# A change to a kernel

A Trainium2 kernel in raw Bass. Each change is traced through the code before it is run; then its result is given, and at the end why.

## The inputs

From the reference program:

~~~python
D_MODEL = 1024
BATCH = 1
SEQ = 512
DEPTH = 2
N_MIXERS = 2
N_RET_LAYERS = (DEPTH + 1) // 2
N_CONV_LAYERS = DEPTH // 2
RET_HEADS = 4
RET_DK = 256
RET_DV = 512
RET_QK = RET_HEADS * RET_DK
RET_V = RET_HEADS * RET_DV
RET_IN = 2 * RET_QK + 2 * RET_V
RET_CHUNK = 128
ROPE_BASE = 10000.0
CONV_WIDTH = 31
MOE_GROUPS = 4
MOE_EXPERTS_PER_GROUP = 8
MOE_EXPERTS = MOE_GROUPS * MOE_EXPERTS_PER_GROUP
MOE_TOPK = 2
MOE_FF = 512
MOE_BLOCK = 128
NORM_EPS = 1e-6
kernel_name = "hybrid_retention_conformer_hmoe"
_drawn_inputs = setup_inputs
def setup_inputs(seed: int = 0) -> dict:
    key = jax.random.key(seed)
    ks = iter(jax.random.split(key, 32))
    D = D_MODEL
    f32 = jnp.float32
    def nrm(shape, scale):
        return jax.random.normal(next(ks), shape, f32) * scale
    x = jax.random.normal(next(ks), (BATCH, SEQ, D), f32)
    offs = jax.random.randint(next(ks), (BATCH, 1), 0, 1024, dtype=jnp.int32)
    positions = (jnp.arange(SEQ, dtype=jnp.int32)[None, :] + offs).astype(jnp.int32)
    return {
        "x": x,
        "positions": positions,
        "norm_mix_g": 1.0 + nrm((DEPTH, D), 0.01),
        "norm_ffn_g": 1.0 + nrm((DEPTH, D), 0.01),
        "ret_w_in": nrm((N_RET_LAYERS, D, RET_IN), D ** -0.5),
        "ret_head_g": 1.0 + nrm((N_RET_LAYERS, RET_V), 0.01),
        "ret_w_out": nrm((N_RET_LAYERS, RET_V, D), RET_V ** -0.5),
        "conv_w_pw1": nrm((N_CONV_LAYERS, D, 2 * D), D ** -0.5),
        "conv_b_pw1": nrm((N_CONV_LAYERS, 2 * D), 0.01),
        "conv_w_dw": nrm((N_CONV_LAYERS, CONV_WIDTH, D), CONV_WIDTH ** -0.5),
        "conv_b_dw": nrm((N_CONV_LAYERS, D), 0.01),
        "conv_ln_g": 1.0 + nrm((N_CONV_LAYERS, D), 0.01),
        "conv_ln_b": nrm((N_CONV_LAYERS, D), 0.01),
        "conv_w_pw2": nrm((N_CONV_LAYERS, D, D), D ** -0.5),
        "conv_b_pw2": nrm((N_CONV_LAYERS, D), 0.01),
        "moe_w_rg": nrm((DEPTH, D, MOE_GROUPS), D ** -0.5),
        "moe_b_rg": nrm((DEPTH, MOE_GROUPS), 0.01),
        "moe_w_re": nrm((DEPTH, D, MOE_EXPERTS), D ** -0.5),
        "moe_b_re": nrm((DEPTH, MOE_EXPERTS), 0.01),
        "moe_w_gate": nrm((DEPTH, MOE_EXPERTS, D, MOE_FF), D ** -0.5),
        "moe_w_up": nrm((DEPTH, MOE_EXPERTS, D, MOE_FF), D ** -0.5),
        "moe_w_down": nrm((DEPTH, MOE_EXPERTS, MOE_FF, D), MOE_FF ** -0.5),
        "final_norm_g": 1.0 + nrm((D,), 0.01),
    }
def setup_inputs(seed=0):
    import zlib
    import numpy as np
    out = dict(_drawn_inputs(seed))
    spreads = {}
    factors = {'ret_head_g': 12.794,
     'conv_b_pw1': 3.908,
     'conv_b_dw': 3.539,
     'conv_ln_g': 33.315,
     'conv_ln_b': 32.31,
     'conv_b_pw2': 21.432,
     'moe_b_rg': 15.118,
     'final_norm_g': 32.057,
     'norm_ffn_g': 5.572,
     'moe_b_re': 4.593}
    for name, (base, spread) in spreads.items():
        noise = np.random.default_rng([zlib.crc32(name.encode()), seed]).standard_normal(out[name].shape)
        drawn = base * np.exp(spread * noise) if base else spread * noise
        out[name] = jnp.asarray(drawn.astype(out[name].dtype))
    for name, factor in factors.items():
        out[name] = (out[name] * factor).astype(out[name].dtype)
    return out
~~~

## The kernel

This version passes the check below. Parts that the changes do not touch are left out, as marked.

~~~python
from contextlib import ExitStack
import numpy as np
import concourse.bass as bass
from concourse import mybir
ALU = mybir.AluOpType
ACT = mybir.ActivationFunctionType
F32 = mybir.dt.float32
F32R = mybir.dt.float32r
I32 = mybir.dt.int32
U32 = mybir.dt.uint32
AX = mybir.AxisListType.X
P = 128
S = 512
D = 1024
NT = S // P
KT = D // P
HEADS, DK, DV = 4, 256, 512
QK, RV = HEADS * DK, HEADS * DV
WIDTH = 31
PAD = WIDTH - 1
NG, NPG = 4, 8
NE = NG * NPG
FF = 512
NL = 2
EPS = 1e-6
BLK = 32
QW = D // 4
GRP = 8
NBLK = 72
BIG = 1.0e6
FAR = 1.0e30
SLOT = 4096
NSLOT = 6
NWT = 4
TILES = 8
C_ID, C_TRI, C_ONE, C_IOTA, C_MOD = 0, 128, 256, 384, 456
C_INV, C_QOFF, C_REV4, C_REV32, C_A = 584, 585, 586, 590, 622
C_EYE, NCONST = 630, 662
G_MIX, G_FFN, G_HEAD, B_PW1, B_DW, LN_G, LN_B, W_DW = 0, 16, 32, 48, 64, 72, 80, 88
G_ROWS = W_DW + KT * WIDTH
NPAR = G_ROWS + NL * KT
DEPTH = 3
LOOPED = NE // DEPTH * DEPTH
ROUNDS = 2
HELD = (15, 13)
DIAGS = 16
TWO_PI = 6.283185307179586
PI = 3.1415925
ROUND = 12582912.0
TURN = (6.28125, 0.0019350051879882812, 3.0199159819567e-07)
class Link:
    def __init__(self, eng, sem):
        self.eng, self.sem, self.n = eng, sem, 0
    def sent(self, ins):
        ins.then_inc(self.sem, 1)
        self.n = self.n + 1
    def wait(self):
        self.eng.wait_ge(self.sem, self.n)
    def done(self, ins):
        self.sent(ins)
        self.wait()
def program(nc, x_in, pos_in, const_in, decay_in, par_in, w_qk, w_v, w_g, w_out, w_pw1, w_pw2, b_pw2,
            w_router, b_router, w_gu0, w_gu1, w_down, g_final, tok_in, out):
    with ExitStack() as ctx:
        def sb(name, shape, dt=F32):
            return ctx.enter_context(nc.sbuf_tensor(name, shape, dt))
        def sem(name):
            return ctx.enter_context(nc.semaphore(name))
        def sems(name, n):
            return [sem(f"{name}{i}") for i in range(n)]
        def next_tensor():
            return -(-nc.sbuf_base // 32) * 32
        ps = ctx.enter_context(nc.psum_tensor("ps", [P, 8, 512], F32))
# ... lines 74 to 86 left out
        const = sb("const", [P, NCONST])
# ... lines 88 to 91 left out
        small = sb("small", [P, 64])
# ... lines 93 to 107 left out
        def over(name, shape, under, words):
            return nc.alloc_sbuf_tensor_at(name, shape, F32R, offset=under + 4 * words)
# ... lines 110 to 122 left out
        ident = const[:, C_ID:C_ID + P]
# ... lines 124 to 185 left out
        hThi_ready, hTlo_ready, oTlo_ready = sem("hThi_ready"), sem("hTlo_ready"), sem("oTlo_ready")
        combined = sem("combined")
# ... lines 188 to 190 left out
        rot_ready, sT_ready, on_ready, x_added = (
            sem(n) for n in ("rot_ready", "sT_ready", "on_ready", "x_added"))
# ... lines 193 to 202 left out
        def both(name):
            return sems(name, NL)
# ... lines 205 to 214 left out
        def expert_base(l, s):
            experts = len(range(s // 3, NE, DEPTH))
            return after_ret[s] + l * (16 * experts + in_conv[s])
# ... lines 218 to 221 left out
        def diagonal(c, n):
            return diag[:, c, n, :] if n < DIAGS else diag_more[:, (n - DIAGS) * KT + c, :]
        def tile_column(output, k):
            return (k % 4) * D + (k // 4) * 512 if output else k * 512
# ... lines 226 to 228 left out
        def _(sp):
            def load_slot(s, w):
                sp.dma_start(places[s], w).then_inc(slot_loaded[s], 16)
            qk_all, v_all, g_all, o_all = (w.rearrange("h p c -> (h p) c") for w in (w_qk, w_v, w_g, w_out))
            sp.dma_start(const[:, :], const_in).then_inc(const_loaded, 16)
            for i in range(NT):
                sp.dma_start(x[:, i, :], x_in[i * P:(i + 1) * P, :]).then_inc(x_loaded[i], 16)
# ... lines 236 to 245 left out
            with sp.Fori(1, HEADS) as h:
# ... lines 247 to 253 left out
                load_slot(3, o_all[bass.ds(h * P, P), :])
            def first_experts(l, tiles):
                sources = [(w_gu0, 0), (w_gu1, 0), (w_down, 0), (w_gu0, 1), (w_gu1, 1), (w_down, 1)]
                for s, (w, e) in enumerate(sources):
                    if s < 4:
                        sp.wait_ge(lo_ready, tiles[s])
                    elif s == 4:
                        sp.wait_ge(tile_used, NWT + tiles[4])
                    load_slot(s, w[l, e])
            first_experts(0, [ret_tiles - n * TILES for n in (3, 2, 1, 0, 0)])
            for l in range(NL):
# ... lines 265 to 306 left out
                if l == 0:
# ... lines 308 to 310 left out
                    split = ret_tiles + pw1_tiles
                    sp.wait_ge(lo_ready, split)
                    load_slot(3, w_gu0[1, 1])
                    sp.wait_ge(conv_mm, ROUNDS)
                    load_slot(2, w_down[1, 0])
                    sp.wait_ge(hTlo_ready, 3 * KT)
                    load_slot(6, w_gu0[1, 2])
                    load_slot(7, w_gu1[1, 2])
                    sp.wait_ge(lo_ready, split + TILES)
                    load_slot(0, w_gu0[1, 0])
                    sp.wait_ge(lo_ready, split + 2 * TILES)
                    load_slot(1, w_gu1[1, 0])
                    sp.wait_ge(tile_used, NWT + split + 2 * TILES)
                    load_slot(4, w_gu1[1, 1])
                    load_slot(5, w_down[1, 1])
# ... lines 326 to 331 left out
            def split_lo(n, place, s, at):
                pool.wait_ge(hi_ready, n + 1)
                nc.gpsimd.tensor_tensor(w_lo[:, place, :], ring[:, s, at:at + 512],
                                        w_hi[:, place, :].bitcast(F32), ALU.subtract).then_inc(lo_ready, 1)
# ... lines 336 to 363 left out
        def _(act):
            link = Link(act, act_link)
            def norm_roots(n, x_ready):
                for i in range(NT):
                    x_ready(i)
                    link.done(nc.scalar.activation(xn[:, i, :], x[:, i, :], ACT.Square, accum_out=ss[:, i:i + 1]))
                    nc.scalar.activation(rt[:, i:i + 1], ss[:, i:i + 1], ACT.Sqrt, bias=eps,
                                         scale=1.0 / D).then_inc(root_ready, 1)
            def split_hi(n, place, s, at):
                act.wait_ge(tile_used, n + 1)
                nc.scalar.copy(w_hi[:, place, :], ring[:, s, at:at + 512]).then_inc(hi_ready, 1)
            def norm_hi(n, m, gain, tiles=range(KT)):
                for k in tiles:
                    act.wait_ge(hT_mm, KT * n + k + 1)
                    nc.scalar.activation(hT_hi[:, k, :], ps[:, k, :], ACT.Copy,
                                         scale=par[:, gain + k:gain + k + 1]).then_inc(hThi_ready, 1)
            def turned_x(n):
                for k in range(0, KT, 2):
                    act.wait_ge(hT_mm, KT * n + k + 1)
                    nc.scalar.copy(hT[:, k, :], ps[:, k, :]).then_inc(hT_even, 1)
            def expert_norm(l):
                act.wait_ge(rstd_ready[l], 1)
                for i in range(NT):
                    nc.scalar.activation(xn[:, i, :], x[:, i, :], ACT.Copy, scale=rstd[:, i:i + 1]) \
                        .then_inc(xn_ready, 1)
            def expert_blocks(l):
                act.wait_ge(exp_arg[l], 1)
                nc.scalar.activation(group_exp, group_exp, ACT.Exp).then_inc(exp_ready[l], 1)
                act.wait_ge(exp_arg[l], 2)
                nc.scalar.activation(expert_exp, expert_exp, ACT.Exp).then_inc(exp_ready[l], 1)
                act.wait_ge(cum_ready[l], 1)
                total = act.value_load(cum[0:1, NE:NE + 1], min_val=NE, max_val=NBLK - 1)
                act.wait_ge(idx_ready[l], 1)
                with act.Fori(0, total) as t:
                    act.wait_ge(gu_mm[l], t + 1)
                    nc.scalar.activation(sg_e[:, :], ps[:, 2, 0:P], ACT.Silu).then_inc(silu_ready[l], 1)
                    act.wait_ge(y_mm[l], t + 1)
                    act.wait_ge(second_mm[l], t + 1)
                    nc.scalar.activation(y_hi[:, :], ps[:, 3, P:P + QW], ACT.Copy,
                                         scale=slots[:, bass.ds(t + NBLK, 1)]).then_inc(y_rounded[l], 1)
            act.dma_start(par[:, :], par_in).then_inc(par_loaded, 16)
            act.wait_ge(par_loaded, 16)
            norm_hi(0, 0, G_MIX, range(0, KT // 2))
            for h in range(HEADS):
                A, B = banks_of[h % 2]
                def split(s, first, last):
                    for k in range(first, last):
                        split_hi(4 * TILES * h + (s * TILES + k), k % NWT, s, tile_column(s == 3, k))
                act.wait_ge(slot_loaded[0], 16 * h + 16)
                split(0, 0, NWT // 2)
                if h == 0:
                    norm_hi(0, 0, G_MIX, range(KT // 2, KT))
                split(0, NWT // 2, NWT)
                if h == 0:
                    for i in range(NT):
                        act.wait_ge(x_loaded[i], 16)
                        link.sent(nc.scalar.activation(xn[:, i, :], x[:, i, :], ACT.Square,
                                                       accum_out=x_ss[:, i:i + 1]))
                    act.wait_ge(pad_zero, 1)
                    link.wait()
                    nc.scalar.activation(x_rt, x_ss, ACT.Sqrt, bias=eps, scale=1.0 / D).then_inc(x_root_ready, 1)
                split(0, NWT, TILES)
                if h == 0:
                    act.wait_ge(trig_arg, 2)
                    nc.scalar.activation(trig[:, :, :], trig[:, :, :], ACT.Sin).then_inc(trig_ready, 1)
                act.wait_ge(slot_loaded[1], 16 * h + 16)
                split(1, 0, TILES)
                act.wait_ge(slot_loaded[2], 16 * h + 16)
                split(2, 0, NWT)
                act.wait_ge(tile_used, 4 * TILES * h + (2 * TILES + NWT))
                if h == 0:
                    act.wait_ge(x_scale_ready, 1)
# ... lines 436 to 439 left out
                act.wait_ge(slot_loaded[3], 16 * h + 16)
                split(3, 0, NWT)
                act.wait_ge(tile_used, 4 * TILES * h + (3 * TILES + NWT))
                for i in range(NT):
                    nc.scalar.activation(sg[:, i, :], ps[:, A + i, :], ACT.Silu, scale=x_rstd[:, i:i + 1]) \
                        .then_inc(sg_ready, 1)
                for i in range(NT):
# ... lines 447 to 450 left out
                    nc.scalar.activation(rt[:, i:i + 1], ss[:, i:i + 1], ACT.Sqrt, bias=x_eps[:, i:i + 1],
                                         scale=1.0 / DV).then_inc(oroot_ready, 1)
                for f in range(NT):
                    act.wait_ge(tr_mm, 4 * h + (f + 1))
                    nc.scalar.activation(oT_hi[:, f, :], ps[:, A + f, :], ACT.Copy,
                                         scale=par[:, 4 * h + G_HEAD + f:4 * h + G_HEAD + f + 1]).then_inc(oT_ready, 1)
                split(3, NWT, TILES)
            turned_x(1)
            norm_roots(0, lambda i: act.wait_ge(x_added, 8 * HEADS + 8))
            expert_norm(0)
            expert_blocks(0)
            def split_conv(first, last):
                for n in range(first, last):
                    if n % TILES == 0:
                        s = n // TILES % 4
                        act.wait_ge(slot_loaded[s], expert_base(1, s) - in_conv[s] + (16 if n < pw1_tiles else 32))
                    split_hi(ret_tiles + n, n % NWT, n // TILES % 4, tile_column(False, n % TILES))
            split_conv(0, NWT)
            nc.scalar.activation(small[:, 40:41], small[:, 0:1], ACT.Sqrt)
            norm_roots(1, lambda i: act.wait_ge(combined, i + 1))
            norm_hi(2, 1, G_MIX + KT)
            split_conv(NWT, TILES)
            for j in range(4):
                split_conv((j + 1) * TILES, (j + 1) * TILES + NWT)
                act.wait_ge(tile_used, ret_tiles + (j + 1) * TILES + NWT)
                for c in (2 * j, 2 * j + 1):
                    if c >= 2:
                        act.wait_ge(u_ready, c - 1)
                    nc.scalar.activation(sig[:, c % 2, :], ps[:, 4 * (j % 2) + 2 + c % 2, :], ACT.Sigmoid,
                                         bias=par[:, B_PW1 + KT + c:B_PW1 + KT + c + 1]).then_inc(sig_ready, 1)
                if j < 3:
                    split_conv((j + 1) * TILES + NWT, (j + 2) * TILES)
            for first, n in ((0, 4), (4, 2)):
                act.wait_ge(conv_mm, first // 4 + 1)
# ... lines 485 to 490 left out
            act.wait_ge(var_mm, 1)
            nc.scalar.activation(ln_root, ps[:, 3, :], ACT.Sqrt, bias=eps, scale=1.0 / D).then_inc(lnroot_ready, 1)
            for k in range(KT):
                act.wait_ge(zn_ready, k + 1)
                nc.scalar.activation(z[:, k, :], z[:, k, :], ACT.Silu, bias=par[:, LN_B + k:LN_B + k + 1],
                                     scale=par[:, LN_G + k:LN_G + k + 1]).then_inc(zh_ready, 1)
                act.wait_ge(zh_ready, k + 1)
                nc.scalar.copy(hT_hi[:, k, :], z[:, k, :]).then_inc(hThi_ready, 1)
            split_conv(pw1_tiles + NWT, pw1_tiles + 2 * TILES)
            turned_x(3)
            norm_roots(2, lambda i: act.wait_ge(x2_added, NT + i + 1))
            expert_norm(1)
            expert_blocks(1)
            nc.scalar.activation(small[:, 40:41], small[:, 0:1], ACT.Sqrt)
            norm_roots(3, lambda i: act.wait_ge(combined, NT + i + 1))
        @block.tensor
        def _(pe):
            def turn_norm(n):
                for i in range(NT):
                    pe.wait_ge(xn_ready, 4 * (n - 1) + i + 1)
                    for k in range(KT):
                        last = nc.tensor.transpose(ps[:, k, i * P:(i + 1) * P], xn[:, i, k * P:(k + 1) * P], ident)
                        if i == NT - 1:
                            last.then_inc(hT_mm, 1)
            def turn_x(added, count):
                for k in range(KT):
                    for i in range(NT):
                        if k == 0:
                            pe.wait_ge(added, count - NT)
                        elif k == KT // 2:
                            pe.wait_ge(added, count - NT + i + 1)
                        last = nc.tensor.transpose(ps[:, k, i * P:(i + 1) * P], x[:, i, k * P:(k + 1) * P], ident)
                    last.then_inc(hT_mm, 1)
            def stay_awake(bank, times):
                for _ in range(times):
                    nc.tensor.matmul(ps[:, bank, :], ident, const[:, 0:512], start=True, stop=True)
            def three(at, lhs, rhs, start, stop):
                nc.tensor.matmul(at, lhs[0], rhs[0], start=start, stop=False)
                nc.tensor.matmul(at, lhs[0], rhs[1], start=False, stop=False)
                return nc.tensor.matmul(at, lhs[1], rhs[0], start=False, stop=stop)
            def product(number, bank, weights_stand, operand=None, begin=True, last=True, tiles=range(TILES),
                        split=None, turned=None, done=None):
                tokens = operand or (hT_hi, hT_lo)
                for k in tiles:
                    w = (w_hi[:, k % NWT, :], w_lo[:, k % NWT, :])
                    pe.wait_ge(lo_ready, number(k) + 1)
                    if split is not None:
                        pe.wait_ge(hThi_ready, split[0] + k + 1)
                        pe.wait_ge(hTlo_ready, split[0] + max(k + 1, split[1]))
                    if turned is not None:
                        pe.wait_ge(oT_ready, turned + (k + 1))
                        pe.wait_ge(oTlo_ready, turned + (k + 1))
                    row = k % 4 if operand else k
                    for m in range(4):
                        cols = slice(m * P, (m + 1) * P)
                        start, stop = begin and k == tiles[0], last and k == tiles[-1]
                        if weights_stand:
                            ins = three(ps[:, bank + m, :], [t[:, cols] for t in w], [t[:, row, :] for t in tokens],
                                        start, stop)
                        else:
                            ins = three(ps[:, bank + m, :], [t[:, row, cols] for t in tokens], w, start, stop)
                        if done is not None and k == tiles[-1] and m < 3:
                            ins.then_inc(done, 1)
                    ins.then_inc(tile_used, 1)
            def pick_rows(l, t):
                pe.wait_ge(rows_known[l], t + 1)
                if not (isinstance(t, int) and t == 0):
                    pe.wait_ge(staged[l], t)
                for i in range(NT):
                    for g in range(4):
                        last = nc.tensor.matmul(ps[32 * g:32 * g + 32, 0, 0:QW], block_rows[:, i, :],
                                                xn[:, i, g * QW:(g + 1) * QW],
                                                start=(i == 0), stop=(i == NT - 1), tile_position=(0, 32 * g))
                last.then_inc(pick_mm[l], 1)
            def route(l):
                for k in range(KT):
                    pe.wait_ge(hT_odd if k % 2 else hT_even, 4 * l + k // 2 + 1)
                    last = nc.tensor.matmul(ps[0:NG + NE, 0, :], wr[:, l, k, :], hT[:, k, :],
                                            start=(k == 0), stop=(k == KT - 1))
                last.then_inc(logitT_mm[l], 1)
                pe.wait_ge(logitT_ready[l], 1)
                for i in range(NT):
                    last = nc.tensor.transpose(ps[:, 1, i * 64:i * 64 + NG + NE], logitsT[:, i * P:(i + 1) * P],
                                               ident[0:NG + NE, 0:NG + NE])
                last.then_inc(logit_mm[l], 1)
                stay_awake(4, 6)
                pe.wait_ge(onehot_ready[l], 1)
                nc.tensor.matmul(ps[:, 5, 0:9 * NE], counting[:, 0, :], onehot_r[:, :], start=True, stop=False)
                for j in range(8):
                    last = nc.tensor.matmul(
                        ps[:, 5, (j + 1) * NE:9 * NE].rearrange("p (r e) -> p r e", e=NE), counting[:, 1, :],
                        onehot_r[:, j * NE:(j + 1) * NE].unsqueeze(1).to_broadcast([P, 8 - j, NE]),
                        start=False, stop=(j == 7))
                last.then_inc(rank_mm[l], 1)
                stay_awake(4, 4)
                for i in range(NT):
                    pe.wait_ge(xn_ready, 4 * (2 * l) + i + 1)
                pick_rows(l, 0)
                pe.wait_ge(spread_ready[l], 1)
                for j in range(8):
                    last = nc.tensor.matmul(ps[:, 7, 0:3 * NBLK].rearrange("p (q b) -> p q b", q=3), slot_hot_r[:, j, :],
                                            block_hot_r[:, :, j, :], start=(j == 0), stop=(j == 7))
                last.then_inc(idx_mm[l], 1)
            def put_rows(half, bank, done):
                for i in range(2):
                    cols = slice((2 * half + i) * P, (2 * half + i + 1) * P)
                    for n, part in enumerate((y_hi, y_lo)):
                        for g in range(4):
                            rows = slice(32 * g, 32 * g + 32)
                            last = nc.tensor.matmul(ps[:, bank + g, i * QW:(i + 1) * QW], slot_tok[rows, cols],
                                                    part[rows, :], start=(i == 0 and n == 0), stop=(i == 1 and n == 1),
                                                    tile_position=(32 * g, 0))
                last.then_inc(done, 1)
# ... lines 604 to 632 left out
            def experts(l):
                with pe.Fori(0, LOOPED // DEPTH) as turn:
                    for n in range(DEPTH):
                        slots = slots_of[n]
                        if n == 0:
                            first = pe.value_load(cum[0:1, bass.ds(DEPTH * turn, 1)], min_val=0, max_val=NBLK - 2)
                        else:
                            first = after
                        after = pe.value_load(cum[0:1, bass.ds(DEPTH * turn + (n + 1), 1)], min_val=1, max_val=NBLK - 1)
                        with pe.Fori(first, after) as t:
                            one_block(l, t, turn, *slots)
                for e in range(LOOPED, NE):
                    first = pe.value_load(cum[0:1, e:e + 1], min_val=0, max_val=NBLK - 2)
                    after = pe.value_load(cum[0:1, e + 1:e + 2], min_val=1, max_val=NBLK - 1)
                    with pe.Fori(first, after) as t:
                        one_block(l, t, e // DEPTH, *slots_of[e % DEPTH])
                total = pe.value_load(cum[0:1, NE:NE + 1], min_val=NE, max_val=NBLK - 1)
                pe.wait_ge(y_split[l], total + 1)
                pe.wait_ge(tok_hot[l], total + 1)
                pe.wait_ge(added[l], 4 * total + 4)
                put_rows(0, 0, first_mm[l])
                put_rows(1, 4, second_mm[l])
            pe.sem_inc(tile_used, NWT)
            pe.wait_ge(const_loaded, 16)
            for i in range(NT):
                pe.wait_ge(x_loaded[i], 16)
                for k in range(KT):
                    last = nc.tensor.transpose(ps[:, k, i * P:(i + 1) * P], x[:, i, k * P:(k + 1) * P], ident)
                    if i == NT - 1:
                        last.then_inc(hT_mm, 1)
            pe.wait_ge(hThi_ready, 1)
            pe.wait_ge(hTlo_ready, 1)
            stay_awake(0, 2)
            with pe.Fori(0, HEADS // 2) as pair:
                for odd in range(2):
                    h, A, B = 2 * pair + odd, *banks_of[odd]
                    def tile(s):
                        return lambda k: 4 * TILES * h + (s * TILES + k)
                    pe.wait_ge(x_added, 8 * h + 4)
                    product(tile(0), A, True, split=(0, 4))
                    pe.wait_ge(x_added, 8 * h + 8)
                    product(tile(1), B, False)
                    pe.wait_ge(rot_ready, 4 * h + 4)
                    product(tile(2), A, False, last=False, tiles=range(TILES // 2))
                    for j in range(NT):
                        pe.wait_ge(v_ready, 4 * h + (j + 1))
                        for d in range(2):
                            last = nc.tensor.matmul(ps[:, B + j, 0:S - j * P], kT[:, d, j * P:(j + 1) * P],
                                                    qT[:, d, j * P:S], start=(d == 0), stop=(d == 1))
                        last.then_inc(sc_mm, 1)
                    product(tile(2), A, False, begin=False, tiles=range(TILES // 2, TILES))
                    pe.wait_ge(sT_ready, 4 * h + 4)
                    for i in range(NT):
                        for j in range(i + 1):
                            last = nc.tensor.matmul(ps[:, B + i, :], sT[:, j, i * P:(i + 1) * P], v[:, j, :],
                                                    start=(j == 0), stop=(j == i))
                        last.then_inc(pv_mm, 1)
                    for i in range(NT):
# ... lines 691 to 693 left out
                        for f in range(NT):
                            last = nc.tensor.transpose(ps[:, A + f, i * P:(i + 1) * P], sg[:, i, f * P:(f + 1) * P],
                                                       ident)
                            if i == NT - 1:
                                last.then_inc(tr_mm, 1)
                    for n, at in enumerate((B, A)):
                        if n:
                            pe.wait_ge(oTlo_ready, 4 * h + 4)
                        product(tile(3), at, False, operand=(oT_hi, oT_lo), tiles=range(4 * n, 4 * n + 4),
                                turned=(4 * h if n == 0 else None))
            turn_x(x_added, 8 * HEADS + 8)
            route(0)
            experts(0)
            pe.wait_ge(combined, 2)
            stay_awake(0, 2)
            pe.wait_ge(combined, NT)
            turn_norm(2)
            pe.wait_ge(hThi_ready, KT + 1)
            pe.wait_ge(hTlo_ready, KT + 1)
            stay_awake(0, 2)
            for j in range(4):
                if j >= 2:
                    pe.wait_ge(u_ready, 2 * j - 2)
                product(lambda k: ret_tiles + j * TILES + k, 4 * (j % 2), True, split=(KT, 4))
            def square(r, c):
                return slice(32 * r, 32 * r + 32), slice(32 * c, 32 * c + 32)
            for m in range(ROUNDS):
                pe.wait_ge(u_ready, (6, 8)[m])
                for n in range(WIDTH - HELD[m]):
                    if n == 0 or n == DIAGS:
                        pe.wait_ge(diag_ready, KT if n == 0 else KT + 4)
                    for c in range(4):
                        for r in range(4):
                            rows, cols = square(r, c)
                            nc.tensor.matmul(ps[cols, 4 * m + r, :], diagonal(4 * m + c, n)[rows, :],
                                             uT[rows, 4 * m + c, HELD[m] + n:HELD[m] + n + S],
                                             start=(n == 0), stop=False, tile_position=(32 * r, 32 * c))
                pe.wait_ge(held_ready, 4 * m + 4)
                for c in range(4):
                    for r in range(4):
                        rows, cols = square(r, c)
                        last = nc.tensor.matmul(ps[cols, 4 * m + r, :], const[rows, C_EYE:C_EYE + BLK],
                                                held[m][rows, c, :], start=False, stop=True,
                                                tile_position=(32 * r, 32 * c))
                last.then_inc(conv_mm, 1)
# ... lines 739 to 750 left out
            for n in range(2):
                product(lambda k: ret_tiles + pw1_tiles + n * TILES + k, 4 * n, False, split=(2 * KT, 0),
                        done=pw2_mm)
            turn_x(x2_added, 2 * NT)
# ... lines 755 to 757 left out
        def _(dve):
            link = Link(dve, dve_link)
            V = nc.vector
            def scale_norm(n, tiles=range(NT)):
                for i in tiles:
                    dve.wait_ge(root_ready, 4 * (n - 1) + i + 1)
                    link.done(V.reciprocal(rstd[:, i:i + 1], rt[:, i:i + 1]))
                    if n < 4:
                        V.tensor_scalar(xn[:, i, :], x[:, i, :], rstd[:, i:i + 1], None, ALU.mult) \
                            .then_inc(xn_ready, 1)
                    else:
                        V.scalar_tensor_tensor(out=xn[:, i, :], in0=x[:, i, :], scalar=rstd[:, i:i + 1],
                                               in1=gfin[:, :], op0=ALU.mult, op1=ALU.mult).then_inc(xn_ready, 1)
            def turned_x(n):
                for k in range(1, KT, 2):
                    dve.wait_ge(hT_mm, KT * n + k + 1)
                    V.tensor_copy(hT[:, k, :], ps[:, k, :]).then_inc(hT_odd, 1)
            def expert_norm(l, n):
                dve.wait_ge(root_ready, 4 * (n - 1) + NT)
                V.reciprocal(rstd[:, :], rt[:, :]).then_inc(rstd_ready[l], 1)
            def norm_lo(n, m, gain):
                for k in range(KT):
                    dve.wait_ge(hThi_ready, KT * m + k + 1)
                    V.scalar_tensor_tensor(out=hT_lo[:, k, :], in0=ps[:, k, :], scalar=par[:, gain + k:gain + k + 1],
                                           in1=hT_hi[:, k, :].bitcast(F32), op0=ALU.mult, op1=ALU.subtract) \
                        .then_inc(hTlo_ready, 1)
            def first_max(l, scores, best, rev, n, oh, ready=None):
                shape = [P, NT, n]
                link.done(V.tensor_tensor(eq[:, :, 0:n], scores, best.unsqueeze(2).to_broadcast(shape), ALU.is_equal))
                link.done(V.tensor_tensor(eq[:, :, 0:n], eq[:, :, 0:n], rev.unsqueeze(1).to_broadcast(shape), ALU.mult))
                link.done(V.tensor_reduce(pick[:, :], eq[:, :, 0:n], AX, ALU.max))
                ins = V.tensor_tensor(oh, eq[:, :, 0:n], pick[:, :].unsqueeze(2).to_broadcast(shape), ALU.is_equal)
                if ready is None:
                    link.done(ins)
                else:
                    ins.then_inc(ready, 1)
            def know_rows(l, t):
                first = isinstance(t, int) and t == 0
                if not first:
                    dve.wait_ge(rows_known[l], t)
                    dve.wait_ge(pick_mm[l], t)
                dve.wait_ge(hot_step[l], 2 * t + 1)
                V.tensor_tensor(both_hot[:, :, :], const[:, C_MOD:C_MOD + BLK].unsqueeze(1).to_broadcast([P, 8, BLK]),
                                pos[:, :].unsqueeze(2).to_broadcast([P, 8, BLK]), ALU.is_equal) \
                    .then_inc(hot_step[l], 1)
                dve.wait_ge(hot_step[l], 2 * t + 2)
                V.tensor_tensor(block_rows[:, :, :], both_hot[:, 0:NT, :], both_hot[:, NT:2 * NT, :], ALU.add) \
                    .then_inc(rows_known[l], 1)
                V.tensor_scalar(pos[:, :], pos[:, :], -float(BLK), None, ALU.add).then_inc(hot_step[l], 1)
            def stage(l, t):
                if not (isinstance(t, int) and t == 0):
                    dve.wait_ge(hgT_ready[l], t)
                dve.wait_ge(pick_mm[l], t + 1)
                V.transpose(hg[:, :, :].rearrange("p k s -> p (k s)"), ps[:, 0, 0:QW]).then_inc(staged[l], 1)
            def turned_block(l, t):
                dve.wait_ge(staged[l], t + 1)
                V.tensor_tensor(hgT[:, :, :], hg[:, :, :],
                                par[:, G_ROWS + KT * l:G_ROWS + KT * (l + 1)].unsqueeze(2).to_broadcast([P, KT, BLK]),
                                ALU.mult).then_inc(hgT_ready[l], 1)
            def route(l):
# ... lines 818 to 876 left out
                V.scalar_tensor_tensor(out=pos[:, :], in0=base[:, :], scalar=float(BLK), in1=rank[:, :],
                                       op0=ALU.mult, op1=ALU.add).then_inc(hot_step[l], 1)
                know_rows(l, 0)
                link.done(V.tensor_copy(ranki[:, :], rank[:, :]))
                link.done(V.tensor_single_scalar(blki[:, :], ranki[:, :], 5, ALU.arith_shift_right))
# ... lines 882 to 884 left out
                link.done(V.tensor_tensor(block_hot[:, :, :],
                                          const[:, C_IOTA:C_IOTA + NBLK].unsqueeze(1).to_broadcast([P, 8, NBLK]),
                                          base[:, :].unsqueeze(2).to_broadcast([P, 8, NBLK]), ALU.is_equal))
                link.sent(V.tensor_tensor(slot_hot_r[:, :, :],
                                          const[:, C_MOD:C_MOD + P].unsqueeze(1).to_broadcast([P, 8, P]),
                                          rank[:, :].unsqueeze(2).to_broadcast([P, 8, P]), ALU.is_equal))
                stage(l, 0)
                link.sent(V.tensor_tensor(block_hot_r[:, 0], block_hot[:, :, :],
                                          coef[:, 0, :].unsqueeze(2).to_broadcast([P, 8, NBLK]), ALU.mult))
                turned_block(l, 0)
                link.done(V.tensor_tensor(block_hot_r[:, 1], block_hot[:, :, :],
                                          coef[:, 1, :].unsqueeze(2).to_broadcast([P, 8, NBLK]), ALU.mult))
                V.tensor_tensor(block_hot_r[:, 2], block_hot[:, :, :],
                                coef[:, 2, :].unsqueeze(2).to_broadcast([P, 8, NBLK]), ALU.mult) \
                    .then_inc(spread_ready[l], 1)
                know_rows(l, 1)
                dve.wait_ge(idx_mm[l], 1)
                link.done(V.tensor_copy(slots[:, NBLK:2 * NBLK], ps[:, 7, 2 * NBLK:3 * NBLK]))
                link.sent(V.tensor_tensor(slots[:, NBLK:2 * NBLK], slots[:, NBLK:2 * NBLK], ps[:, 7, NBLK:2 * NBLK],
                                          ALU.add))
                link.done(V.tensor_copy(slots[:, 0:NBLK], ps[:, 7, 0:NBLK]))
                V.sem_inc(idx_ready[l], 1)
                link.sent(V.tensor_scalar(y_hi[:, :], const[:, 0:QW], 0.0, None, ALU.mult))
                link.sent(V.tensor_scalar(y_lo[:, :], const[:, 0:QW], 0.0, None, ALU.mult))
                link.done(V.tensor_scalar(slot_tok[:, :], const[:, 0:S], 0.0, None, ALU.mult))
                V.sem_inc(y_split[l], 1)
                V.sem_inc(tok_hot[l], 1)
                V.sem_inc(added[l], 4)
            def add_tile(i, bank):
                return V.tensor_tensor(x[:, i, :].rearrange("p (g c) -> p g c", g=4),
                                       x[:, i, :].rearrange("p (g c) -> p g c", g=4),
                                       ps[:, bank:bank + 4, i % 2 * QW:(i % 2 + 1) * QW], ALU.add)
            def expert_blocks(l, n):
                total = dve.value_load(cum[0:1, NE:NE + 1], min_val=NE, max_val=NBLK - 1)
                with dve.Fori(0, total) as t:
                    dve.wait_ge(first_mm[l], t + 1)
                    add_tile(0, 4).then_inc(added[l], 1)
                    add_tile(1, 4).then_inc(added[l], 1)
                    dve.wait_ge(silu_ready[l], t + 1)
                    V.tensor_tensor(a_e[:, :], sg_e[:, :], ps[:, 2, P:2 * P], ALU.mult).then_inc(act_ready[l], 1)
                    dve.wait_ge(act_ready[l], t + 1)
                    V.transpose(aT_e[:, :], a_e[:, :]).then_inc(aT_ready[l], 1)
                    stage(l, t + 1)
                    turned_block(l, t + 1)
                    dve.wait_ge(second_mm[l], t + 1)
                    add_tile(2, 4).then_inc(added[l], 1)
                    add_tile(3, 4).then_inc(added[l], 1)
                    dve.wait_ge(y_rounded[l], t + 1)
                    V.scalar_tensor_tensor(out=y_lo[:, :], in0=ps[:, 3, P:P + QW],
                                           scalar=slots[:, bass.ds(t + NBLK, 1)], in1=y_hi[:, :].bitcast(F32),
                                           op0=ALU.mult, op1=ALU.subtract).then_inc(y_split[l], 1)
                    know_rows(l, t + 2)
                if l == 1:
                    dve.wait_ge(gfin_loaded, 16)
                for i in range(NT):
                    if i % 2 == 0:
                        dve.wait_ge(second_mm[l] if i else first_mm[l], total + 1)
                    dve.wait_ge(added[l], 4 * total + (i + 1))
                    add_tile(i, 4 if i > 1 else 0).then_inc(combined, 1)
                    if i > 1:
                        scale_norm(n, [i - 2])
                scale_norm(n, [NT - 2, NT - 1])
            V.memset(small[:, 0:4], EPS).then_inc(pad_zero, 1)
            link.done(V.memset(cum[:, 0:1], 0))
            dve.wait_ge(par_loaded, 16)
            norm_lo(0, 0, G_MIX)
            V.sem_inc(x_added, 8)
            dve.wait_ge(const_loaded, 16)
            dve.wait_ge(pos_loaded, 16)
            link.done(V.tensor_copy(ang, area_b[:, 0:S].bitcast(I32)))
            link.done(V.tensor_scalar(ang, ang, const[:, C_INV:C_INV + 1], None, ALU.mult))
            link.done(V.tensor_scalar(turns, ang, 1.0 / TWO_PI, ROUND, ALU.mult, ALU.add))
            link.done(V.tensor_scalar(turns, turns, ROUND, None, ALU.subtract))
            for n, part in enumerate(TURN):
                link.done(V.scalar_tensor_tensor(out=ang, in0=turns, scalar=-part, in1=ang, op0=ALU.mult, op1=ALU.add))
            V.tensor_scalar(sin, ang, PI, -PI, ALU.min, ALU.max).then_inc(trig_arg, 1)
            link.done(V.tensor_scalar(low, ang, TWO_PI / 4, None, ALU.add))
            link.done(V.tensor_scalar(wrap, low, PI, -TWO_PI, ALU.is_gt, ALU.mult))
            link.done(V.tensor_tensor(low, low, wrap, ALU.add))
            V.tensor_scalar(cos, low, PI, -PI, ALU.min, ALU.max).then_inc(trig_arg, 1)
            dve.wait_ge(x_root_ready, 1)
            link.done(V.reciprocal(x_rstd, x_rt))
            V.tensor_scalar(x_eps, x_ss, EPS / D, EPS * EPS, ALU.mult, ALU.add)
            V.tensor_tensor(x_rstd2, x_rstd, x_rstd, ALU.mult).then_inc(x_scale_ready, 1)
            for n, at in enumerate((C_TRI, C_ONE)):
                link.sent(V.tensor_copy(counting[:, n, :], const[:, at:at + P]))
            dve.wait_ge(router_loaded, 48)
            for l in range(NL):
# ... lines 973 to 976 left out
            with dve.Fori(0, HEADS // 2) as pair:
                for odd in range(2):
                    h, A, B = 2 * pair + odd, *banks_of[odd]
                    for n, dst in enumerate((qT, kT)):
                        lo, hi = ps[:, A + 2 * n, :], ps[:, A + 2 * n + 1, :]
                        if n == 0:
                            dve.wait_ge(tile_used, 4 * TILES * h + (TILES + NWT))
                        if n == 1:
                            dve.wait_ge(rot_ready, 4 * h + 2)
# ... lines 986 to 1010 left out
                    for m in range(8):
                        i, n = m % 4, m // 4
                        if i == 0:
                            dve.wait_ge(tile_used, 4 * TILES * h + (3 * TILES + 4 * (n + 1) + NWT))
                        V.tensor_tensor(x[:, i, n * 512:(n + 1) * 512], x[:, i, n * 512:(n + 1) * 512], ps[:, (A if n else B) + i, :],
                                        ALU.add).then_inc(x_added, 1)
            dve.wait_ge(x_added, 8 * HEADS + 8)
            turned_x(1)
            expert_norm(0, 1)
# ... lines 1020 to 1034 left out
            def glu(j):
                for c in (2 * j, 2 * j + 1):
                    dve.wait_ge(sig_ready, c + 1)
                    V.scalar_tensor_tensor(out=uT[:, c, PAD:PAD + S], in0=ps[:, 4 * (j % 2) + c % 2, :],
                                           scalar=par[:, B_PW1 + c:B_PW1 + c + 1], in1=sig[:, c % 2, :],
                                           op0=ALU.add, op1=ALU.mult).then_inc(u_ready, 1)
# ... lines 1041 to 1081 left out
            def scale_z(k):
                V.tensor_tensor(z[:, k, :], z[:, k, :], ln_scale, ALU.mult).then_inc(zn_ready, 1)
            scale_z(0)
            scale_z(1)
            for k in range(KT):
                dve.wait_ge(hThi_ready, 2 * KT + k + 1)
                V.tensor_tensor(hT_lo[:, k, :], z[:, k, :], hT_hi[:, k, :].bitcast(F32), ALU.subtract) \
                    .then_inc(hTlo_ready, 1)
                if k + 2 < KT:
                    scale_z(k + 2)
            for n in range(2):
                for i in range(NT):
                    if i < 3:
                        dve.wait_ge(pw2_mm, 3 * n + i + 1)
                    else:
                        dve.wait_ge(tile_used, NWT + ret_tiles + pw1_tiles + (n + 1) * TILES)
                    V.tensor_tensor(x[:, i, n * 512:(n + 1) * 512], x[:, i, n * 512:(n + 1) * 512],
                                    ps[:, 4 * n + i, :], ALU.add).then_inc(x2_added, 1)
# ... lines 1100 to 1103 left out
_NAMES = ("x_in", "pos_in", "const_in", "decay_in", "par_in", "w_qk", "w_v", "w_g", "w_out", "w_pw1", "w_pw2", "b_pw2",
# ... lines 1105 to 1126 left out
def kernel(**inputs):
# ... lines 1128 to 1130 left out
    const, decay = shape_constants()
    def strips(w):
        return w.reshape(NL, 4, KT, BLK).transpose(1, 3, 0, 2).reshape(P, NL * KT)
    def columns(w):
        return w.reshape(-1, P).T
    def crossed(w):
        return w.reshape(2, 4, 4, BLK, -1).transpose(0, 2, 1, 3, 4).reshape(D, -1)
# ... lines 1138 to 1143 left out
    def slots(w):
        n = w.shape[1]
        return w.reshape(KT, P, n, 512).transpose(2, 1, 0, 3).reshape(n, P, SLOT)
    def tiled(w):
        rows, cols = w.shape[2:]
        return w.reshape(NL, NG, NPG, 4, rows // P, BLK, cols).transpose(0, 2, 1, 3, 5, 4, 6).reshape(NL, NE, P, SLOT)
# ... lines 1150 to 1166 left out
    aps = [nc.dram_tensor(n, arrays[n].shape, mybir.dt.from_np(arrays[n].dtype), kind="ExternalInput").ap()
           for n in _NAMES]
    out = nc.dram_tensor("out", (S, D), F32, kind="ExternalOutput").ap()
# ... lines 1170 to 1173 left out
~~~

## The check

Each version is built for the chip and then run in the instruction-level simulator with its race detector on. The run must end, and the outputs must be finite and agree with the reference within bounds. A version can fail by a data race, a semaphore race, a deadlock, NaN or inf, wrong values, a read of memory that it has not written, or a refusal by the build. The simulator fills memory that was never written with NaN and refuses most reads of bytes that still belong to an earlier tile. The race detector takes semaphore waits and drains, with what follows from them, as order. Queue order serves between TensorE's matmuls and transposes, except in the row-tile case below; on another engine it does not order a compute instruction's write after an earlier compute instruction's read, whatever the distance. It also counts as data races, when nothing orders them, two engines on one PSUM bank and 32-partition quadrant, reads included; two matmuls from different row tiles of one tiling mode into one bank and quadrant; and two Pool instructions in which different Q7 cores both read or both write the same 16 partitions, the cores being counted from each operand's start partition. A wait on an engine's compute instruction covers its earlier compute instructions. Most reads of SBUF or PSUM bytes last written under another tensor's name are refused, padding included.

## Change 1, to the kernel above

~~~diff
--- before.py
+++ after.py
@@ -402,6 +402,8 @@
                     nc.scalar.activation(y_hi[:, :], ps[:, 3, P:P + QW], ACT.Copy,
                                          scale=slots[:, bass.ds(t + NBLK, 1)]).then_inc(y_rounded[l], 1)
             act.dma_start(par[:, :], par_in).then_inc(par_loaded, 16)
+            act.wait_ge(pad_zero, 1)
+            nc.scalar.activation(small[:, 40:41], small[:, 0:1], ACT.Copy, scale=small[:, 1:2])
             act.wait_ge(par_loaded, 16)
             norm_hi(0, 0, G_MIX, range(0, KT // 2))
             for h in range(HEADS):
@@ -465,10 +467,12 @@
                         s = n // TILES % 4
                         act.wait_ge(slot_loaded[s], expert_base(1, s) - in_conv[s] + (16 if n < pw1_tiles else 32))
                     split_hi(ret_tiles + n, n % NWT, n // TILES % 4, tile_column(False, n % TILES))
-            split_conv(0, NWT)
+            split_conv(0, 2)
             nc.scalar.activation(small[:, 40:41], small[:, 0:1], ACT.Sqrt)
             norm_roots(1, lambda i: act.wait_ge(combined, i + 1))
-            norm_hi(2, 1, G_MIX + KT)
+            norm_hi(2, 1, G_MIX + KT, range(0, KT // 2))
+            split_conv(2, NWT)
+            norm_hi(2, 1, G_MIX + KT, range(KT // 2, KT))
             split_conv(NWT, TILES)
             for j in range(4):
                 split_conv((j + 1) * TILES, (j + 1) * TILES + NWT)
@@ -521,9 +525,9 @@
                             pe.wait_ge(added, count - NT + i + 1)
                         last = nc.tensor.transpose(ps[:, k, i * P:(i + 1) * P], x[:, i, k * P:(k + 1) * P], ident)
                     last.then_inc(hT_mm, 1)
-            def stay_awake(bank, times):
+            def stay_awake(bank, times, cols=512):
                 for _ in range(times):
-                    nc.tensor.matmul(ps[:, bank, :], ident, const[:, 0:512], start=True, stop=True)
+                    nc.tensor.matmul(ps[:, bank, 0:cols], ident, const[:, 0:cols], start=True, stop=True)
             def three(at, lhs, rhs, start, stop):
                 nc.tensor.matmul(at, lhs[0], rhs[0], start=start, stop=False)
                 nc.tensor.matmul(at, lhs[0], rhs[1], start=False, stop=False)
@@ -536,12 +540,14 @@
                     pe.wait_ge(lo_ready, number(k) + 1)
                     if split is not None:
                         pe.wait_ge(hThi_ready, split[0] + k + 1)
-                        pe.wait_ge(hTlo_ready, split[0] + max(k + 1, split[1]))
+                        pe.wait_ge(hTlo_ready, split[0] + k + 1)
                     if turned is not None:
                         pe.wait_ge(oT_ready, turned + (k + 1))
                         pe.wait_ge(oTlo_ready, turned + (k + 1))
                     row = k % 4 if operand else k
                     for m in range(4):
+                        if split is not None and k == tiles[0] and 0 < m < split[1]:
+                            pe.wait_ge(hTlo_ready, split[0] + m + 1)
                         cols = slice(m * P, (m + 1) * P)
                         start, stop = begin and k == tiles[0], last and k == tiles[-1]
                         if weights_stand:
@@ -660,9 +666,6 @@
                     last = nc.tensor.transpose(ps[:, k, i * P:(i + 1) * P], x[:, i, k * P:(k + 1) * P], ident)
                     if i == NT - 1:
                         last.then_inc(hT_mm, 1)
-            pe.wait_ge(hThi_ready, 1)
-            pe.wait_ge(hTlo_ready, 1)
-            stay_awake(0, 2)
             with pe.Fori(0, HEADS // 2) as pair:
                 for odd in range(2):
                     h, A, B = 2 * pair + odd, *banks_of[odd]
@@ -704,13 +707,10 @@
             turn_x(x_added, 8 * HEADS + 8)
             route(0)
             experts(0)
-            pe.wait_ge(combined, 2)
-            stay_awake(0, 2)
+            pe.wait_ge(combined, 1)
+            stay_awake(0, 4, QW)
             pe.wait_ge(combined, NT)
             turn_norm(2)
-            pe.wait_ge(hThi_ready, KT + 1)
-            pe.wait_ge(hTlo_ready, KT + 1)
-            stay_awake(0, 2)
             for j in range(4):
                 if j >= 2:
                     pe.wait_ge(u_ready, 2 * j - 2)
@@ -775,8 +775,8 @@
             def expert_norm(l, n):
                 dve.wait_ge(root_ready, 4 * (n - 1) + NT)
                 V.reciprocal(rstd[:, :], rt[:, :]).then_inc(rstd_ready[l], 1)
-            def norm_lo(n, m, gain):
-                for k in range(KT):
+            def norm_lo(n, m, gain, tiles=range(KT)):
+                for k in tiles:
                     dve.wait_ge(hThi_ready, KT * m + k + 1)
                     V.scalar_tensor_tensor(out=hT_lo[:, k, :], in0=ps[:, k, :], scalar=par[:, gain + k:gain + k + 1],
                                            in1=hT_hi[:, k, :].bitcast(F32), op0=ALU.mult, op1=ALU.subtract) \
@@ -897,7 +897,6 @@
                 V.tensor_tensor(block_hot_r[:, 2], block_hot[:, :, :],
                                 coef[:, 2, :].unsqueeze(2).to_broadcast([P, 8, NBLK]), ALU.mult) \
                     .then_inc(spread_ready[l], 1)
-                know_rows(l, 1)
                 dve.wait_ge(idx_mm[l], 1)
                 link.done(V.tensor_copy(slots[:, NBLK:2 * NBLK], ps[:, 7, 2 * NBLK:3 * NBLK]))
                 link.sent(V.tensor_tensor(slots[:, NBLK:2 * NBLK], slots[:, NBLK:2 * NBLK], ps[:, 7, NBLK:2 * NBLK],
@@ -917,6 +916,7 @@
             def expert_blocks(l, n):
                 total = dve.value_load(cum[0:1, NE:NE + 1], min_val=NE, max_val=NBLK - 1)
                 with dve.Fori(0, total) as t:
+                    know_rows(l, t + 1)
                     dve.wait_ge(first_mm[l], t + 1)
                     add_tile(0, 4).then_inc(added[l], 1)
                     add_tile(1, 4).then_inc(added[l], 1)
@@ -933,7 +933,6 @@
                     V.scalar_tensor_tensor(out=y_lo[:, :], in0=ps[:, 3, P:P + QW],
                                            scalar=slots[:, bass.ds(t + NBLK, 1)], in1=y_hi[:, :].bitcast(F32),
                                            op0=ALU.mult, op1=ALU.subtract).then_inc(y_split[l], 1)
-                    know_rows(l, t + 2)
                 if l == 1:
                     dve.wait_ge(gfin_loaded, 16)
                 for i in range(NT):
@@ -947,8 +946,10 @@
             V.memset(small[:, 0:4], EPS).then_inc(pad_zero, 1)
             link.done(V.memset(cum[:, 0:1], 0))
             dve.wait_ge(par_loaded, 16)
-            norm_lo(0, 0, G_MIX)
-            V.sem_inc(x_added, 8)
+            norm_lo(0, 0, G_MIX, range(0, KT // 2))
+            V.sem_inc(x_added, 4)
+            norm_lo(0, 0, G_MIX, range(KT // 2, KT))
+            V.sem_inc(x_added, 4)
             dve.wait_ge(const_loaded, 16)
             dve.wait_ge(pos_loaded, 16)
             link.done(V.tensor_copy(ang, area_b[:, 0:S].bitcast(I32)))
~~~

### Trace

1. Hunks in order.
   - ACT prologue: wait on `pad_zero`, then a Copy from `small[:, 0:1]`, scale `small[:, 1:2]`, into `small[:, 40:41]`.
   - ACT layer 1: `split_conv(0, NWT)` and `norm_hi(2, ...)` each become two halves, interleaved.
   - `stay_awake` gains `cols`, limiting the columns of its bank.
   - `product`: the per-k wait on `hTlo_ready` loses `max(k + 1, split[1])`; waits for m = 1 to 3 appear at the first k.
   - PE prologue: two waits and `stay_awake(0, 2)` go.
   - PE after `experts(0)`: `combined` wait goes from 2 to 1, filler becomes `stay_awake(0, 4, QW)`; the two waits and filler after `turn_norm(2)` go.
   - `norm_lo` gains `tiles`.
   - DVE `know_rows(l, 1)` leaves `route`; `know_rows(l, t + 1)` opens each trip of `expert_blocks`, and the closing `know_rows(l, t + 2)` goes.
   - DVE prologue: `norm_lo` in halves, each followed by `V.sem_inc(x_added, 4)`.

2. Are the new Copy's inputs written? `V.memset(small[:, 0:4], EPS).then_inc(pad_zero, 1)` covers columns 0 and 1 under the name `small`. The only printed increment of `pad_zero` rides on the memset itself, so it signals completion. DVE issues the memset first, before any wait, so ACT cannot hang there. A [P, 1] scale operand is legal on ScalarE per the Trainium skill's ScalarE page. Column 40 is next written by the Sqrt in layer 1. Between them ACT executes `link.wait()`, which covers its earlier instructions. EPS times EPS is finite. This place holds.

3. Can the reordered ACT section hang? `ret_tiles` is taken as 4 * 8 * 4 = 128 from the head loop's numbering. Tiles 130 and 131 need `tile_used` of 131 and 132; `pe.sem_inc(tile_used, NWT)` gives 4 and retention gives 128, so 132 is present. The slot wait falls only at n % 8 == 0, inside `split_conv(0, 2)`. The first `norm_hi` half needs `hT_mm` 17 to 20, given by `turn_norm(2)`, which waits on `combined` and `xn_ready` and on no split tile. PE needs tile 128 first, already split. `hThi_ready` still counts 9 to 16 in k order. Pool's lines around `split_lo` are partly left out, so whether Pool has other work queued behind tiles 130 and 131 is not visible; no printed dependency leads from there to `turn_norm(2)`.

4. Does dropping the `max` let a product overwrite transposed data still being read? In layer 1, j = 0, the banks are 0 to 3 and `norm_lo` tile m reads `ps[:, m, :]`.
   - k = 0, m = 0 waits for `hTlo_ready` 9, so bank 0 has been read.
   - m = 1, 2, 3 wait for 10, 11, 12, so banks 1, 2, 3 have been read. `norm_lo` itself waits on `hThi_ready`, so ACT's read of each bank is earlier still.
   - k = 7 waits for 16, so j = 1 in banks 4 to 7 follows every read.
   - For `split=(2 * KT, 0)`, `0 < m < 0` is false and `max(k + 1, 0)` equals k + 1.
   
   The accumulation order on each bank is unchanged.

5. Does splitting the `x_added` seed open something in head 0? The sum loop drains B before A, and the next head's A waits for 8h + 4, so the banks alternate. `banks_of` is not printed; the removed filler wrote bank 0 after the first `hTlo_ready`, and `split=(0, 4)` protects banks 0 to 3, which fits A = 0 for head 0. Then `x_added` 4 suffices alongside the m waits 2, 3, 4. `V.sem_inc` alone is no completion signal, but `product(tile(1), B, False)` follows tile(0)'s k = 7, which waited for `hTlo_ready` 8, attached to the instructions. Totals remain 8, so later thresholds such as 8 * HEADS + 8 hold.

6. Does moving `know_rows` starve or hang a block? At t = 0, `know_rows(l, 1)` waits for `rows_known` 1, `pick_mm` 1 and `hot_step` 3. `route` supplies all: `know_rows(l, 0)` leaves `hot_step` at 1 + 2 = 3, and `stage(l, 0)` has already waited for `pick_mm` 1. At t = 5 it waits for `pick_mm` 6, which `stage(l, 5)` of trip 4 already waited for. At the last trip, t = total - 1, it makes `rows_known` total + 1, enough for picking rows t + 1 = total, which `stage(l, t + 1)` expects with `pick_mm` total + 1. `one_block` is left out, so its exact pick index is unseen, but DVE consumes no later pick. At t = 0 the move past `idx_mm` is harmless: that PE group depends on `pick_rows(l, 0)` and `spread_ready`, not on `rows_known` 2. The chain does not hang on the printed lines.

7. Are the removed waits in the PE prologue and after `turn_norm(2)` needed elsewhere? They ordered only the bank 0 filler that leaves with them; `product` repeats `hThi_ready` and `hTlo_ready` at k = 0.

8. Is bank 0 free when the narrowed filler runs after `experts(0)`? PE now does `pe.wait_ge(combined, 1)` and then four matmuls into `ps[:, 0, 0:256]`. On DVE the end of `expert_blocks` runs, for i = 0 and 1, `add_tile(i, 4 if i > 1 else 0).then_inc(combined, 1)`, with operand `ps[:, bank:bank + 4, i % 2 * QW:(i % 2 + 1) * QW]`.
   - i = 0 reads banks 0 to 3, columns 0 to 255, and makes `combined` 1.
   - i = 1 reads banks 0 to 3, columns 256 to 511, and makes `combined` 2.
   
   So the filler avoids the bytes of i = 1 but shares bank 0 with it, on all four quadrants. Before the change the wait for 2 put both reads ahead of the filler.

9. Could another wait separate them? Before add 1, DVE waits for `added[l]` 4 * total + 2. The seed of 4 plus 4 per trip already gives 4 * total + 4, and `put_rows` on PE itself needed that value, so nothing there follows the filler. `first_mm` total + 1 was waited for at i = 0 and precedes the filler on PE. PE waits for `combined` NT only after the filler. No semaphore runs from filler to add 1, nor from add 1 to filler.

10. Do disjoint columns excuse it? The Trainium skill's PSUM page says a TensorE write and a VectorE read in the same bank and quadrant collide even at disjoint columns, and advises guarding by bank and quadrant. The check states the same rule. The accesses are unordered on every schedule.

11. Weighing: steps 2 to 7 reveal no earlier failure, with hidden Pool, bank-table and `one_block` lines as the remaining doubt. The pair in steps 8 to 10 is certain: DVE's `add_tile(1, 0)` against PE's `stay_awake(0, 4, QW)` in PSUM bank 0, first met at the end of layer 0's experts. The forecast is a data race reported as a PSUM bank conflict.

Verdict before the run: it fails with a data race (chance of passing: 4 in 100).

### Result

The version failed with a data race.

~~~text
PsumBankConflict: PSUM bank conflict (core 0): PE WRITE(ps) and the earlier DVE READ(ps) both use PSUM bank 0, partitions 0-31, and nothing orders them: the earlier instruction is DVE instruction #805 and engine PE is only synchronized with DVE instructions through #804.
Prior Instruction I-6446 : DVE TensorTensor wait:S[added0]>=R[DVE_tmp_6443] out=[dt.float32@x_set+1024:[[4096, 128], [1, 1024]]] in=[dt.float32@x_set+1024:[[4096, 128], [1, 1024]], dt.float32@ps_set+256:[[4096, 128], [512, 4], [1, 256]]] op=AluOpType.add  update:S[combined]++1
Current Instruction I-3635 :  PE Matmult wait:S[combined]>=1 out=[dt.float32@ps_set:[[4096, 128], [1, 256]]] in=[dt.float32@const_set:[[662, 128], [1, 256]], dt.float32@const_set:[[662, 128], [1, 128]]] start_tensor_calc=True stop_tensor_calc=True tile_size=(128, 128) tile_position=(0, 0) 
~~~

## Trying a fix

Steps 8 to 10 found it. I-6446, DVE #805, is `add_tile(1, 0)`: offset 256, banks 0 to 3, raising `combined` to 2. I-3635, the filler's matmul, waits only for `combined` 1, so covers DVE through #804. It needs `combined` 2; its `QW` width may stay.

~~~diff
--- before.py
+++ after.py
@@ -708,5 +708,5 @@
             route(0)
             experts(0)
-            pe.wait_ge(combined, 1)
+            pe.wait_ge(combined, 2)
             stay_awake(0, 4, QW)
             pe.wait_ge(combined, NT)
~~~

With `combined` at 2, both DVE adds on banks 0 to 3 have completed before the filler writes bank 0; the remaining adds read banks 4 to 7. The count comes from DVE without any need for the filler, so no deadlock arises. `turn_norm(2)` still waits for `NT`. The remaining risk is a hidden fault behind this one, in left-out Pool lines, `banks_of` or `one_block`, from the split normalisation or the moved `know_rows`. Chance of passing: 88 in 100.

The patched version passed the check.

The run confirms that the pair is ordered and that no further fault shows in the check; the patched version was not run on a chip. The patch cures the fault with the one wait that was at fault. It gives up the filler's overlap with the second add and keeps `stay_awake(0, 4, QW)`. The moved `know_rows`, the halved seed and the split norm passed only together; no run tested one alone.

## Why change 1 failed

The deciding rule is that two engines on one PSUM bank and 32-partition quadrant need an order, even on disjoint columns; the check states it and the Trainium skill's PSUM page measures it. Before the change, the wait for `combined` 2 protected these lines.

On a chip an overlap would be harmful: by the PSUM page, status 1004 and wrong data for the reader, which here updates `x` (not run).

The trace in hindsight. The forecast was right. Step 8 decided it by matching `combined` 1 to the i = 0 add; steps 9 and 10 closed the escapes through other semaphores and disjoint columns.

Recounted and holding: in step 3, 4 * 8 * 4 = 128 plus `NWT` gives 132; in step 6, `hot_step` 1 + 2 = 3; in step 9, the `added` seed and trips give 4 * total + 4.

Step 5 inferred bank A = 0 because `banks_of` is not printed; steps 3 and 6 rested partly on Pool and `one_block` lines left out. The patched version keeps the split order, the halved seed and the moved `know_rows`, and it passed, so those doubts are settled for the check.

To carry over. When a wait that guards one engine's access to a PSUM bank is lowered, list which accesses by the other engines to that bank and quadrant, reads included, each count covers. Each of them needs an order, and disjoint columns do not replace it.
